# A change to a kernel

A Trainium2 kernel in raw Bass. Each change is traced through the code before it is run; then its result is given, and at the end why.

## The inputs

From the reference program:

~~~python
D_MODEL = 1024
BATCH = 1
SEQ = 256
DEPTH = 2
HEAD_DIM = 64
ROT_DIM = HEAD_DIM // 4
ROPE_THETA = 500000.0
NORM_EPS = 1e-6
Q_BLOCK = 128
D_FF = 2816
NEG_INF = -1e30
A_GROUPS = 4
A_CHUNK = 128
A_WIDTH = A_GROUPS * HEAD_DIM
B_HEADS = 12
B_KV_HEADS = 3
B_WIDTH = B_HEADS * HEAD_DIM
B_KV_WIDTH = B_KV_HEADS * HEAD_DIM
CMP_LEN = 32
CMP_STRIDE = 16
CMP_HIDDEN = 256
SLC_BLOCK = 64
SLC_TOPN = 8
WINDOW = 512
N_BRANCH = 3
FORCE_SCORE = 1e4
C_HEADS = 8
C_WIDTH = C_HEADS * HEAD_DIM
IDX_HEADS = 4
IDX_DIM = 32
IDX_ROT = IDX_DIM // 4
DSA_TOPK = 256
D_HEADS = 8
D_WIDTH = D_HEADS * HEAD_DIM
MOBA_BLOCK = 256
MOBA_TOPK = 3
EVEN_SPLITS = (2 * A_WIDTH, B_WIDTH) + (B_KV_WIDTH,) * 6 + (B_HEADS * N_BRANCH,)
ODD_SPLITS = (C_WIDTH, HEAD_DIM, HEAD_DIM, IDX_HEADS * IDX_DIM, IDX_DIM, IDX_HEADS, D_WIDTH, D_WIDTH, D_WIDTH)
EVEN_IN = sum(EVEN_SPLITS)
ODD_IN = sum(ODD_SPLITS)
MIX_OUT = A_WIDTH + B_WIDTH
N_EVEN = (DEPTH + 1) // 2
N_ODD = DEPTH // 2
RWKV_HEADS = 8
def setup_inputs(seed=0):
    out = dict(first_inputs(seed))
    for name, value in second_inputs(seed + 1).items():
        if name != "x":
            out[name + "_2"] = value
    return out
def setup_inputs(seed=0):
    import zlib
    import numpy as np
    out = dict(_drawn_inputs(seed))
    spreads = {}
    factors = {'rwkv_ln_g_2': 4.416,
     'rwkv_ln_b_2': 2.934,
     'vres_b_2': 81.53,
     'mla_q_norm_g_2': 8.0,
     'mla_kv_norm_g_2': 5.687,
     'mla_qk_norm_q_2': 8.0,
     'mla_qk_norm_k_2': 8.0,
     'gdn_norm_g_2': 3.225,
     'vres_mu_2': 8.0,
     'vres_down_2': 4.417,
     'vres_up_2': 4.374,
     'ple_norm_g_2': 2.668}
    for name, (base, spread) in spreads.items():
        noise = np.random.default_rng([zlib.crc32(name.encode()), seed]).standard_normal(out[name].shape)
        drawn = base * np.exp(spread * noise) if base else spread * noise
        out[name] = jnp.asarray(drawn.astype(out[name].dtype))
    for name, factor in factors.items():
        out[name] = (out[name] * factor).astype(out[name].dtype)
    return out
~~~

## The kernel

This version passes the check below. Parts that the changes do not touch are left out, as marked.

~~~python
from collections import namedtuple
from contextlib import ExitStack
import numpy as np
import concourse.bass as bass
from concourse import mybir
F32 = mybir.dt.float32
BF16 = mybir.dt.bfloat16
I32 = mybir.dt.int32
U32 = mybir.dt.uint32
ALU = mybir.AluOpType
ACT = mybir.ActivationFunctionType
AX = mybir.AxisListType.X
P = 128
S = 256
TB = S // P
D = 1024
KT = D // P
HD = 64
BANK = 512
GROUP = 256
# ... lines 21 to 23 left out
RING = 9 * UNIT
# ... lines 25 to 63 left out
    where, at = {}, 0
# ... lines 65 to 86 left out
    where, at = {}, 0
# ... lines 88 to 97 left out
    where, at = {}, 0
# ... lines 99 to 106 left out
    out, at = [], 0
# ... lines 108 to 119 left out
EVEN_CHUNKS = [512] * 4 + [420]
ODD_CHUNKS = [292] + [512] * 4
# ... lines 122 to 143 left out
NE, QUAD, BLOCK, ROUNDS, GROUPS = 8, 4, 32, 3, 14
# ... lines 145 to 158 left out
    for at, (group, kind, i) in enumerate(mixture_units()):
# ... lines 160 to 216 left out
class Program:
    def __init__(self, nc, inp, tables):
# ... lines 219 to 222 left out
        self.before = None
# ... lines 224 to 232 left out
        self.mean, self.rstd, self.warm = stats[:, 4:6], stats[:, 6:8], stats[:, 8:9]
# ... lines 234 to 240 left out
        self.psum = self.ctx.enter_context(nc.psum_tensor("psum", [P, 8, BANK], F32))
        self.x = self.x_sb[:].rearrange("p (b d) -> p b d", b=TB)
        self.xT = self.xT_sb[:].rearrange("p (k t) -> p k t", k=KT)
# ... lines 244 to 249 left out
        at, n = self.const_at[name]
        return self.consts[:, at:at + n]
    def col(self, name):
        at, n = self.col_at[name]
# ... lines 254 to 261 left out
        at, n = self.row_at[name]
# ... lines 263 to 268 left out
    def solo(self, engine, steps, loads=()):
# ... lines 270 to 275 left out
class Phase:
    def __init__(self, prog):
        self.prog = prog
# ... lines 279 to 289 left out
    def semaphore(self, name):
        s = self.ctx.enter_context(self.prog.nc.semaphore(f"{name}_{self.number}"))
        self.sems.append(s)
        return s
# ... lines 294 to 297 left out
        self.prog.before = self
class Steps:
    def __init__(self, eng, sem):
        self.eng, self.sem, self.n = eng, sem, 0
# ... lines 302 to 306 left out
class Arena:
    def __init__(self, prog, at=0):
        self.prog, self.at = prog, at
# ... lines 310 to 321 left out
class Weights:
    def __init__(self, prog, pieces):
        self.prog, self.pieces = prog, pieces
        self.arrived = {}
    def buffer(self, i):
        src, at = self.pieces[i]
        return self.prog.ring[:, at:at + src.shape[1]] if isinstance(at, int) else at
# ... lines 329 to 337 left out
    def wait(self, eng, i):
        eng.wait_ge(*self.arrived[i])
    def missing(self):
        return [i for i in range(len(self.pieces)) if i not in self.arrived]
def chunk_weights(prog, flat, widths, places, kt=KT):
    pieces, at = [], 0
# ... lines 344 to 347 left out
FFN_LAYOUTS = {
# ... lines 349 to 352 left out
def ffn_weights(prog, stream, first, total, layout):
    slots, sums = FFN_LAYOUTS[layout]
# ... lines 355 to 359 left out
    w.slots, w.sums, w.down = slots, sums, total + 1
    return w
def transposes(prog, sources, dst, width=P, gains=None):
    n = len(sources)
    banks = [(b, min(4, n - 4 * b)) for b in range(-(-n // 4))]
    with prog.phase() as ph:
        bank_full, emptied = ph.semaphore("bank_full"), [ph.semaphore("emptied_by_scalar"), ph.semaphore("emptied_by_vector")]
# ... lines 367 to 375 left out
        def empty(eng, which, scale):
# ... lines 377 to 394 left out
class Head:
    def __init__(self, prog, ph, xn, gain, scaled=True, rows=None, rstd=None):
        self.prog, self.xn, self.gain, self.scaled = prog, xn, gain, scaled
        self.rows, self.rstd = (prog.x, prog.rstd) if rows is None else (rows, rstd)
        self.piece_scaled, self.turned = ph.semaphore("piece_scaled"), ph.semaphore("turned")
        self.turned_by = [ph.semaphore("xT_by_scalar"), ph.semaphore("xT_by_vector")]
    def on_tensor(self, pe):
        prog = self.prog
# ... lines 403 to 415 left out
    def on_vector(self, dve):
        prog = self.prog
# ... lines 418 to 431 left out
        prog = self.prog
# ... lines 433 to 438 left out
class Tail:
    def __init__(self, prog, ph, junk, order=None):
        self.prog, self.junk = prog, junk
        self.order = order or [(b, n) for b in range(TB) for n in range(2)]
        self.added, self.squared = ph.semaphore("added"), ph.semaphore("squared")
        self.mean_ready, self.rooted, self.rstd_ready = (ph.semaphore(n) for n in ("mean_ready", "rooted", "rstd_ready"))
    def on_scalar(self, act):
        prog = self.prog
# ... lines 447 to 455 left out
    def on_vector(self, dve):
        prog = self.prog
        dve.wait_ge(self.squared, 2 * TB)
        dve.scalar_tensor_tensor(prog.mean, prog.ssq[:, :, 0], EPS, prog.ssq[:, :, 1], ALU.add, ALU.add)\
           .then_inc(self.mean_ready, 1)
        dve.wait_ge(self.rooted, 1)
        dve.reciprocal(prog.rstd, prog.mean).then_inc(self.rstd_ready, 1)
class TwoNorms:
    def __init__(self, prog, ph, junk, order, gain, rows):
        self.prog, self.junk, self.order, self.gain, self.rows = prog, junk, order, gain, rows
        self.added, self.squared = ph.semaphore("added"), ph.semaphore("squared")
        self.gained, self.gained_squared = ph.semaphore("gained"), ph.semaphore("gained_squared")
        self.means_ready, self.rooted, self.rstds_ready = (ph.semaphore(n) for n in ("means_ready", "rooted", "rstds_ready"))
    def on_scalar(self, act):
        prog = self.prog
# ... lines 471 to 490 left out
        prog = self.prog
        first, both = prog.two_means[:, 0:2], prog.two_means[:, 2:4]
# ... lines 493 to 502 left out
FIRST_ROWS, LAST_ROWS = ((0, 0), (0, 1)), ((1, 0), (1, 1))
# ... lines 504 to 506 left out
        last = pe.transpose(prog.psum[:, bank, k * P:(k + 1) * P], prog.x[:, b, n * BANK + k * P:n * BANK + (k + 1) * P], prog.ident)
# ... lines 508 to 512 left out
class Exit:
    def __init__(self, prog, ph, junk, gain, banks, norm=True):
        self.prog, self.junk, self.gain, self.banks, self.norm = prog, junk, gain, banks, norm
        self.added, self.squared = ph.semaphore("added"), ph.semaphore("squared")
        self.turned, self.copied = ph.semaphore("first_rows_turned"), ph.semaphore("first_rows_copied")
    def on_tensor(self, pe, i):
        pe.wait_ge(self.added, i + 1)
        turn_block(self.prog, pe, FIRST_ROWS[i], self.banks[i]).then_inc(self.turned, 1)
    def on_scalar(self, act):
        prog = self.prog
# ... lines 523 to 533 left out
class Entry:
    def __init__(self, prog, ph, junk, gain, banks, blocks=LAST_ROWS, norm=True):
        self.prog, self.junk, self.gain, self.banks, self.blocks, self.norm = prog, junk, gain, banks, blocks, norm
        self.turned, self.copied = ph.semaphore("rows_turned"), ph.semaphore("rows_copied")
        self.squared, self.mean_ready, self.rooted, self.ready = (
            ph.semaphore(n) for n in ("entry_squared", "entry_mean_ready", "entry_rooted", "entry_rstd_ready"))
    def on_tensor(self, pe):
        for block, bank in zip(self.blocks, self.banks):
            turn_block(self.prog, pe, block, bank).then_inc(self.turned, 1)
# ... lines 543 to 545 left out
    def on_vector(self, dve):
        for i, ((b, n), bank) in enumerate(zip(self.blocks, self.banks)):
            dve.wait_ge(self.turned, i + 1)
            to, of = self.prog.xT[:, 4 * n:4 * n + 4, b * P:(b + 1) * P], self.prog.psum[:, bank, :].rearrange("p (k t) -> p k t", k=4)
            if self.gain is None:
                dve.tensor_copy(to, of).then_inc(self.copied, 1)
            else:
                dve.tensor_tensor(to, of, spread(self.gain[:, 4 * n:4 * n + 4].unsqueeze(2), 4, P), ALU.mult).then_inc(self.copied, 1)
# ... lines 554 to 560 left out
    def mean_on_vector(self, dve):
        prog = self.prog
        dve.wait_ge(self.squared, len(self.blocks))
        dve.scalar_tensor_tensor(prog.mean, prog.ssq[:, :, 0], EPS, prog.ssq[:, :, 1], ALU.add, ALU.add).then_inc(self.mean_ready, 1)
    def invert_on_vector(self, dve):
        dve.wait_ge(self.rooted, 1)
        dve.reciprocal(self.prog.rstd, self.prog.mean).then_inc(self.ready, 1)
def stay_busy(prog, pe, bank, n):
    zeros = prog.const("zero").bitcast(BF16)[:, 0:P]
    for _ in range(n):
        pe.matmul(prog.psum[:, bank, :], zeros, spread(zeros.unsqueeze(1), 4, P), start=True, stop=True)
# ... lines 572 to 579 left out
POSTED = {name: i + 1 for i, name in enumerate(("u2", "v", "up1", "gate1", "hidden1", "up0", "hidden0"))}
def feed_forward(prog, weights, gain, factor=1.0, after=(), side=None, loads=None, meanwhile=None, fresh=False, exit_gain=None, then="rows", last_norm=None):
    total, psum, ring = FF_PAIRS, prog.psum, prog.ring
    mem = Arena(prog)
# ... lines 584 to 590 left out
    u2, v, first_gate, gate1, p1 = (mem.take(GROUP) for _ in range(5))
# ... lines 592 to 597 left out
        at = weights.slots[c % 3]
# ... lines 599 to 610 left out
    def hidden_of(g):
        blocks = {"11": hT[:, g, 0, :], "12": hT[:, g, 1, :], "21": hT[:, g, 2, :], "22": hT[:, g, 3, :]}
# ... lines 613 to 618 left out
    posted_at = lambda c, name: 7 * c + POSTED[name]
    with prog.phase() as ph:
        made, turned, acc_made, pair_used = (ph.semaphore(n) for n in ("made", "blocks_turned", "acc_made", "pair_used"))
        x_mixed_done, summed, posted, first_posted = (
            ph.semaphore(n) for n in ("x_mixed", "weights_summed", "posted", "first_gate"))
        mixed, down_summed, settled = (ph.semaphore(n) for n in ("hidden_mixed", "down_summed", "settled"))
        silu_ready, copied, p1_copied = (ph.semaphore(n) for n in ("silu_ready", "hidden_copied", "p1_copied"))
        entry = Entry(prog, ph, entry_junk, gain, (6, 7, 3, 4), FIRST_ROWS + LAST_ROWS if fresh else LAST_ROWS)
# ... lines 627 to 774 left out
        def _(dve):
# ... lines 776 to 804 left out
            def sums_behind(c, i):
                if c < total - 1:
                    sum_up(c + 1, i)
                else:
                    sum_down(0, i)
# ... lines 810 to 849 left out
            def finish(c):
# ... lines 851 to 855 left out
                dve.tensor_tensor(up[:, 0, :], u2, bank("P3"), ALU.add).then_inc(posted, 1)
                dve.wait_ge(posted, posted_at(c, "up0"))
                dve.scalar_tensor_tensor(up[:, 0, :], up[:, 0, :], prog.rstd[:, 0:1], silu[:, 0, :], ALU.mult, ALU.mult).then_inc(posted, 1)
                dve.wait_ge(posted, posted_at(c, "hidden0"))
                if c:
                    dve.wait_ge(copied, c)
# ... lines 862 to 870 left out
            for c in range(1, total):
# ... lines 872 to 879 left out
                else:
# ... lines 881 to 884 left out
                    sums_behind(c, 3)
# ... lines 886 to 892 left out
            for g in range(2, total):
                for i in range(4):
                    sum_down(g, i)
                if meanwhile and g == 3:
                    meanwhile.on_vector(dve)
                if side and g == 7:
                    side.mean_on_vector(dve)
                if side and g == 8:
                    side.invert_on_vector(dve)
# ... lines 902 to 908 left out
            add(0, 0, p1_wide).then_inc(settled, 1)
            wait_acc("P2")
            dve.wait_ge(settled, 1)
            add(0, 0, acc("P2")).then_inc(tail.added, 1)
            wait_acc("P6")
            dve.tensor_tensor(u2_wide, acc("P6"), p1_wide, ALU.add).then_inc(settled, 1)
            wait_acc("P5")
            add(0, 1, acc("P5")).then_inc(settled, 1)
            add(1, 1, acc("P5")).then_inc(settled, 1)
            dve.wait_ge(settled, 3)
            add(0, 1, u2_wide).then_inc(settled, 1)
            wait_acc("P3")
            dve.wait_ge(settled, 5)
# ... lines 922 to 927 left out
            dve.tensor_tensor(v_wide, acc("P7"), u2_wide, ALU.add).then_inc(settled, 1)
            dve.wait_ge(settled, 6)
            add(1, 1, v_wide).then_inc(tail.added, 1)
            add(1, 0, v_wide).then_inc(settled, 1)
# ... lines 932 to 934 left out
            dve.wait_ge(settled, 7)
# ... lines 936 to 942 left out
BLOCK_PRODUCTS = ("P1", "P2", "P5", "P6", "P3", "P7", "P4")
BLOCK_FACTORS = {"P1": ("11", "11"), "P2": ("12", "21"), "P3": ("S4", "22"), "P4": ("22", "T4"),
                 "P5": ("S1", "T1"), "P6": ("S2", "T2"), "P7": ("S3", "T3")}
class SevenProducts:
    def __init__(self, prog, ph, weights, lhsT, banks, mem, order=BLOCK_PRODUCTS):
        self.prog, self.weights, self.banks, self.order = prog, weights, banks, order
        low, high, half = slice(0, KT // 2), slice(KT // 2, KT), KT // 2
        w = [weights.buffer(c).rearrange("p (k n) -> p k n", k=KT) for c in range(2)]
# ... lines 951 to 956 left out
        self.mixed, self.summed, self.made = (ph.semaphore(n) for n in ("rows_mixed", "weights_summed", "blocks_made"))
    def bank(self, name):
        return self.prog.psum[:, self.banks[name], :]
    def wait_made(self, eng, name):
        eng.wait_ge(self.made, self.order.index(name) + 1)
    def mix_on_vector(self, dve, i):
        out, a, b, op = (("S1", "21", "22", ALU.add), ("S2", "S1", "11", ALU.subtract),
                         ("S4", "12", "S2", ALU.subtract), ("S3", "11", "21", ALU.subtract))[i]
        if i in (1, 2):
            dve.wait_ge(self.mixed, i)
        dve.tensor_tensor(self.a[out], self.a[a], self.a[b], op).then_inc(self.mixed, 1)
    def sum_on_vector(self, dve, i):
        out, a, b = (("T1", "12", "11"), ("T2", "22", "T1"), ("T3", "22", "12"), ("T4", "T2", "21"))[i]
        if i == 0:
            self.weights.wait(dve, 0)
            self.weights.wait(dve, 1)
        elif i in (1, 3):
            dve.wait_ge(self.summed, i)
        dve.tensor_tensor(self.w[out], self.w[a], self.w[b], ALU.subtract).then_inc(self.summed, 1)
    def on_tensor(self, pe, name, wait_rows=None, fresh=True):
# ... lines 977 to 981 left out
        else:
            self.weights.wait(pe, int(right[1]) - 1)
# ... lines 984 to 986 left out
            last = pe.matmul(self.bank(name), self.a[left][:, k, :], self.w[right][:, k, :], start=(fresh and k == 0), stop=(k == KT // 2 - 1),
                             skip_group_check=not fresh)
        last.then_inc(self.made, 1)
# ... lines 990 to 997 stand in the diff
        self.made, self.mixed, self.summed, self.p1_copied, self.posted, self.settled = (ph.semaphore(n) for n in (
            "blocks_made", "rows_mixed", "weights_summed", "p1_copied", "blocks_posted", "chunks_settled"))
    def order(self, c):
        return PRODUCTS if c else FIRST_PRODUCTS
    def made_at(self, c, name):
        return 7 * c + self.order(c).index(name) + 1
    def posted_at(self, c, name):
        return 1 if name == "c11" else 5 * c + 1 + CHUNK_POSTED.index(name)
    def half(self, c):
        return self.widths[c] // 2
# ... lines 1008 to 1012 left out
    def block(self, c, b, n):
        at = self.bases[c] + n * self.half(c)
        return self.z[:, b, at:at + self.half(c)]
    def factor(self, c, name):
# ... lines 1017 to 1029 stand in the diff
                pe.wait_ge(self.settled, 4 * (c - 1) + 2)
        elif name == "P6" and c:
            pe.wait_ge(self.posted, self.posted_at(c - 1, "c21"))
        elif name == "P5" and c:
            pe.wait_ge(self.posted, self.posted_at(c - 1, "c12"))
        elif name == "P7" and c:
            pe.wait_ge(self.posted, self.posted_at(c - 1, "v"))
        elif name == "P4":
            pe.wait_ge(self.posted, self.posted_at(c, "u2"))
        elif name == "P2" and c:
            pe.wait_ge(self.p1_copied, c + 1)
        elif name == "P3":
            pe.wait_ge(self.posted, self.posted_at(c, "c22"))
# ... lines 1043 to 1052 left out
    def copy_p1(self, act, c):
        act.wait_ge(self.made, self.made_at(c, "P1"))
        if c:
            act.wait_ge(self.posted, self.posted_at(c - 1, "u2"))
        act.activation(self.temps(c)[0][:, 0:self.half(c)], self.bank(c, "P1"), ACT.Copy).then_inc(self.p1_copied, 1)
    def settle(self, act, c, name, func=ACT.Copy):
        b, n = {"c22": (1, 1), "c11": (0, 0), "c21": (1, 0), "c12": (0, 1)}[name]
        to = of = self.block(c, b, n)
        if name == "c11" and c:
            act.wait_ge(self.made, self.made_at(c, "P2"))
            of = self.bank(c, "P1")
        else:
            act.wait_ge(self.posted, self.posted_at(c, name))
        act.activation(to, of, func, scale=self.prog.rstd[:, b:b + 1]).then_inc(self.settled, 1)
    def mix_on_vector(self, dve, i):
        out, a, b, op = (("S1", "21", "22", ALU.add), ("S2", "S1", "11", ALU.subtract),
                         ("S3", "11", "21", ALU.subtract), ("S4", "12", "S2", ALU.subtract))[i]
        if i in (1, 3):
            dve.wait_ge(self.mixed, i)
        dve.tensor_tensor(self.x[out], self.x[a], self.x[b], op).then_inc(self.mixed, 1)
# ... lines 1073 to 1079 stand in the diff
            dve.wait_ge(self.made, self.made_at(c - 1, ("P5", "P6", None, "P4")[i]))
        dve.tensor_tensor(self.factor(c, out), self.factor(c, a), self.factor(c, b), ALU.subtract).then_inc(self.summed, 1)
    def post(self, dve, c, name):
        h = self.half(c)
        p1, u2, v = (t[:, 0:h] for t in self.temps(c))
        if name == "u2":
            dve.wait_ge(self.made, self.made_at(c, "P6"))
            dve.wait_ge(self.p1_copied, c + 1)
            last = dve.tensor_tensor(u2, p1, self.bank(c, "P6"), ALU.add)
        elif name == "v":
            dve.wait_ge(self.made, self.made_at(c, "P7"))
            dve.wait_ge(self.posted, self.posted_at(c, "u2"))
            last = dve.tensor_tensor(v, self.bank(c, "P7"), u2, ALU.add)
        elif name == "c22":
            dve.wait_ge(self.made, self.made_at(c, "P5"))
            dve.wait_ge(self.posted, self.posted_at(c, "v"))
            last = dve.tensor_tensor(self.block(c, 1, 1), self.bank(c, "P5"), v, ALU.add)
        elif name == "c11":
# ... lines 1098 to 1100 left out
        elif name == "c21":
            dve.wait_ge(self.made, self.made_at(c, "P4"))
            last = dve.tensor_tensor(self.block(c, 1, 0), v, self.bank(c, "P4"), ALU.subtract)
        else:
            dve.wait_ge(self.made, self.made_at(c, "P3"))
            last = dve.tensor_tensor(self.block(c, 0, 1), u2, self.bank(c, "P3"), ALU.add)
        last.then_inc(self.posted, 1)
def add_projection(prog, weights, lhsT, junk, gain, mem, spare):
    p1, u2, v = (mem.take(BANK) for _ in range(3))
    with prog.phase() as ph:
        p1_copied, settled = ph.semaphore("p1_copied"), ph.semaphore("settled")
# ... lines 1112 to 1114 left out
        def _(pe):
            for name in BLOCK_PRODUCTS:
                seven.on_tensor(pe, name)
                if name == "P6":
                    tail.on_tensor(pe, 0)
                elif name == "P7":
                    pe.wait_ge(p1_copied, 1)
                    tail.on_tensor(pe, 1)
        @ph.block.scalar
        def _(act):
            seven.wait_made(act, "P1")
            act.activation(p1, seven.bank("P1"), ACT.Copy).then_inc(p1_copied, 1)
            tail.on_scalar(act)
        @ph.block.vector
        def _(dve):
# ... lines 1130 to 1132 left out
            seven.mix_on_vector(dve, 0)
            seven.sum_on_vector(dve, 0)
            seven.mix_on_vector(dve, 1)
            seven.sum_on_vector(dve, 1)
            seven.mix_on_vector(dve, 2)
            seven.sum_on_vector(dve, 2)
            seven.mix_on_vector(dve, 3)
            seven.sum_on_vector(dve, 3)
            dve.wait_ge(p1_copied, 1)
            add(0, 0, p1).then_inc(settled, 1)
            seven.wait_made(dve, "P2")
            dve.wait_ge(settled, 1)
            add(0, 0, seven.bank("P2")).then_inc(tail.added, 1)
            seven.wait_made(dve, "P5")
            add(0, 1, seven.bank("P5")).then_inc(settled, 1)
            add(1, 1, seven.bank("P5")).then_inc(settled, 1)
            seven.wait_made(dve, "P6")
            dve.tensor_tensor(u2, seven.bank("P6"), p1, ALU.add).then_inc(settled, 1)
            dve.wait_ge(settled, 4)
            add(0, 1, u2).then_inc(settled, 1)
            seven.wait_made(dve, "P3")
            dve.wait_ge(settled, 5)
            add(0, 1, seven.bank("P3")).then_inc(tail.added, 1)
            seven.wait_made(dve, "P7")
            dve.tensor_tensor(v, seven.bank("P7"), u2, ALU.add).then_inc(settled, 1)
            dve.wait_ge(settled, 6)
            add(1, 0, v).then_inc(settled, 1)
            add(1, 1, v).then_inc(tail.added, 1)
            seven.wait_made(dve, "P4")
            dve.wait_ge(settled, 7)
            add(1, 0, seven.bank("P4"), ALU.subtract).then_inc(tail.added, 1)
SCORE_SCALE = HD ** -0.5
class Group:
    def __init__(self, jobs, places, opens, hide=None, mask=None, gate=None, out=()):
        self.jobs, self.places, self.opens, self.hide, self.mask, self.gate, self.out = jobs, places, opens, hide, mask, gate, out
        self.half = len(jobs[0])
        self.count = 2 * self.half
        self.n = jobs[0][0][1].shape[1]
        self.keys, self.blocks = min(self.n, P), -(-self.n // P)
        self.banks = {bank for bank, at in places}
class OutputTurn:
    def __init__(self, source, dst):
        self.source, self.dst = source, dst
def attention(prog, groups, mem, plain=None):
# ... lines 1177 to 1179 left out
    least, sums = mem.take(4, 16), mem.take(4, 16)
    psum = prog.psum
# ... lines 1182 to 1190 left out
    with prog.phase() as ph:
# ... lines 1192 to 1257 left out
        def _(dve):
# ... lines 1259 to 1289 left out
            def empty(i, g):
                if g.out:
                    dve.wait_ge(product, i + 1)
                for dst, bank, n in g.out:
                    dve.tensor_copy(dst, psum[:, bank, 0:n * P].rearrange("p (k t) -> p k t", k=n)).then_inc(out_copied, 1)
# ... lines 1295 to 1341 left out
    at, n = prog.const_at["hide_halves"]
# ... lines 1343 to 1348 left out
        for at in range(0, pairs, per):
# ... lines 1350 to 1355 left out
class RopeTables:
    def __init__(self, prog):
        self.prog = prog
        n1, n2 = prog.const_at["freq"][1], prog.const_at["freq2"][1]
        self.n1, self.n = n1, n1 + n2
        prog.cos = prog.rope[:, 0:TB * self.n].rearrange("p (b f) -> p b f", b=TB)
        prog.sin = prog.rope[:, TB * self.n:2 * TB * self.n].rearrange("p (b f) -> p b f", b=TB)
# ... lines 1363 to 1365 left out
    def begin(self, ph):
        self.step, self.wrapped_angles, self.tables = ph.semaphore("rope_step"), ph.semaphore("wrapped_angles"), ph.semaphore("rope_tables")
    def on_vector(self, dve):
        prog, pos, angle, turns, r, wrapped, n, n1 = self.prog, self.pos, self.angle, self.turns, self.r, self.wrapped, self.n, self.n1
# ... lines 1370 to 1420 left out
def heads_of(z, at, n, width=HD):
# ... lines 1422 to 1424 left out
def even_mixer(prog, w_in, w_out, w_next, exit_gain):
    NH, NG = 12, 3
    PAIRS6 = NH // 2
    NC = 15
    KC, VC, Q5, A, KS, Q0, VS, VW, GL = 0, 256, 512, 640, 1152, 1536, 2176, 2368, 2560
    KPOS, FIRST = 1152, 6
    mem = Arena(prog)
# ... lines 1432 to 1436 left out
    ssq, scale, gates = mem.take(TB), mem.take(TB), mem.take(TB, 36)
# ... lines 1438 to 1440 left out
    blocks = mem.take(2, 16, HD)
    sums, hidden = mem.take(S), mem.take(2, P)
    k_cmp, v_cmp = mem.take(NG * NC), mem.take(NG, HD)
    squares = mem.take(256)
    weight_sums = [prog.ring[:, RING - 2048 + i * 1024:RING - 1024 + i * 1024].rearrange("p (k n) -> p k n", k=KT // 2) for i in range(2)]
    weight_sums.append(mem.take(KT // 2, GROUP))
    assert mem.at <= prog.arena_size - EVEN_WEIGHTS
    row_mixes = qT[:, 1:5].rearrange("p i r t -> p i (r t)").rearrange("p i (k t) -> p i k t", k=KT // 2)
# ... lines 1449 to 1457 left out
    psum = prog.psum
    raw_pair = lambda b, p: z[:, b, Q5:Q5 + P] if p == 5 else z[:, b, Q0 + p * P:Q0 + (p + 1) * P]
    rot_pair = lambda b, p: rot[:, b, (16 if p == 5 else 6 + 2 * p) * HD:(18 if p == 5 else 8 + 2 * p) * HD]
    with prog.phase() as ph:
        q5_moved, doubled, unturned, rotated = ph.semaphore("q5_moved"), ph.semaphore("doubled"), ph.semaphore("plain_copied"), ph.semaphore("rotated")
        turned = ph.semaphore("tiles_turned")
        turned_by = [ph.semaphore("copied_by_scalar"), ph.semaphore("copied_by_vector")]
        gathered = [ph.semaphore("keys_gathered"), ph.semaphore("values_gathered")]
        padded, summed, sums_copied, sums_turned, hid, made, copied = (
# ... lines 1467 to 1470 left out
        entry = Entry(prog, ph, entry_junk, prog.col("mix_norm0"), (6, 7))
        blocks_of = BlockedChunks(prog, ph, w_in, EVEN_CHUNKS, z, (0, A, KPOS, KPOS + 512, VS), weight_sums, row_mixes,
# ... lines 1473 to 1486 left out
        def _(pe):
            def chunk(c):
                for name in blocks_of.order(c):
                    blocks_of.on_tensor(pe, c, name)
                    if c == 3 and name == "P7":
                        turn_sums()
# ... lines 1493 to 1561 left out
        def _(act):
            def fill(f):
                act.wait_ge(turned, f + 1)
                act.activation(fill_to(f), psum[:, fill_bank(f), :], ACT.Copy, scale=-SCORE_SCALE if f >= 5 else 1.0)\
                   .then_inc(turned_by[0], 1)
            def settle(c, func=ACT.Copy):
                for name in ("c22", "c11", "c21", "c12"):
                    blocks_of.settle(act, c, name, func)
# ... lines 1570 to 1619 left out
        def _(dve):
            do = Steps(dve, step)
            def fill(f):
                dve.wait_ge(turned, f + 1)
                if f >= 5:
                    dve.tensor_scalar(fill_to(f), psum[:, fill_bank(f), :], -SCORE_SCALE, None, ALU.mult).then_inc(turned_by[1], 1)
                else:
                    dve.tensor_copy(fill_to(f), psum[:, fill_bank(f), :]).then_inc(turned_by[1], 1)
            def sums_behind(c, *which):
                for i in which:
                    if c < len(EVEN_CHUNKS):
                        blocks_of.sum_on_vector(dve, c, i)
            post = lambda c, *names: [blocks_of.post(dve, c, name) for name in names]
            blocks_of.sum_on_vector(dve, 0, 0)
            entry.on_vector(dve)
            dve.wait_ge(entry.copied, len(entry.blocks))
# ... lines 1636 to 1662 left out
            post(2, "u2", "v", "c22")
            sums_behind(3, 0, 1)
            post(2, "c21")
            sums_behind(3, 2, 3)
            post(2, "c12")
            dve.wait_ge(squared, TB)
            dve.tensor_scalar(ssq, ssq, EPS, None, ALU.add).then_inc(mean_ready, 1)
            dve.wait_ge(blocks_of.settled, 12)
# ... lines 1671 to 1676 left out
            post(3, "u2", "v", "c22")
            sums_behind(4, 0, 1)
            post(3, "c21")
            sums_behind(4, 2, 3)
            post(3, "c12")
            dve.wait_ge(made, 1)
            dve.tensor_copy(k_cmp, psum[:, 4, 0:NG * NC]).then_inc(copied, 1)
            dve.wait_ge(made, 2)
            dve.tensor_copy(v_cmp[0:NC], psum[0:NC, 5, 0:NG * HD].rearrange("p (g d) -> p g d", g=NG)).then_inc(copied, 1)
# ... lines 1686 to 1693 left out
            dve.wait_ge(blocks_of.settled, 16)
            rotate_to(do, prog, heads_of(z, KPOS + 512, 8), heads_of(rot, 8 * HD, 8), 0, 8, work, rotated, 3)
            post(4, "u2", "v", "c22", "c21", "c12")
# ... lines 1697 to 1703 left out
        def _(pool):
            plain = lambda v, at, n: v[:, :, at:at + n * HD].rearrange("p b (h d) -> p b h d", h=n)[:, :, :, 16:HD]
            for x in range(2):
                last = pool.memset(blocks[:, x, :, NG * NC:HD], 0.0)
            last.then_inc(padded, 1)
            first = z[:, :, 0:512].rearrange("p b (x n) -> p b x n", x=2)
            pool.wait_ge(blocks_of.settled, 4)
# ... lines 1711 to 1718 left out
            pool.wait_ge(blocks_of.settled, 12)
            pool.tensor_copy(plain(rot, 0, 8), plain(z, KPOS, 8)).then_inc(unturned, 1)
            pool.wait_ge(blocks_of.settled, 16)
# ... lines 1722 to 1751 left out
    mem = Arena(prog)
    add_projection(prog, w_out, oT, mem.take(2, BANK), exit_gain, mem, Arena(prog, o_end))
def odd_mixer(prog, w_in, w_out, w_next, exit_gain):
    NH, NI, ID, TOP = 8, 4, 32, 64
    QI, KI, WI, KC, VC, QD, KD, QC, VD = (0, 128, 160, 164, 228, 292, 804, 1316, 1828)
    mem = Arena(prog)
    z = mem.take(TB, 2340)
    o_end = mem.at
    work = mem.take(2 * TB * NH * 8)
    kc2, ki4 = mem.take(TB, 2, HD), mem.take(TB, NI, ID)
    small = mem.take(3, S)
    qiT, kiT, kcT = (small[:, i, :] for i in range(3))
    xn_at = mem.at
    heads_T = mem.take(3, 4, S)
    qdT, kdT, qcT = (heads_T[:, i] for i in range(3))
# ... lines 1767 to 1826 stand in the diff
                if b:
                    pe.wait_ge(rectified, 1)
                for h in range(NI):
                    rows = slice(h * ID, (h + 1) * ID)
# ... lines 1831 to 1838 stand in the diff
                for j in range(2):
                    f = 2 + 2 * i + j
# ... lines 1841 to 1848 stand in the diff
            if f == 0:
                return small[:, 0:2, :].rearrange("p i t -> p (i t)")
            if f == 1:
# ... lines 1852 to 1854 left out
        @ph.block.scalar
        def _(act):
            def fill(f):
# ... lines 1858 to 1884 stand in the diff
        def _(pool):
            pool.wait_ge(rotated, 3)
            pool.tensor_copy(kc2, spread(z[:, :, KC:KC + HD].unsqueeze(2), TB, 2, HD)).then_inc(doubled, 1)
            pool.tensor_copy(ki4, spread(z[:, :, KI:KI + ID].unsqueeze(2), TB, NI, ID)).then_inc(doubled, 1)
            pool.wait_ge(doubled, 2)
        @ph.block.vector
        def _(dve):
            do = Steps(dve, step)
            def fill(f):
                dve.wait_ge(turned, f + 1)
                n = S if f == 1 else 2 * S
                if f in QUERIES:
                    dve.tensor_scalar(fill_to(f), psum[:, fill_bank(f), 0:n], -SCORE_SCALE, None, ALU.mult).then_inc(turned_by[1], 1)
                else:
                    dve.tensor_copy(fill_to(f), psum[:, fill_bank(f), 0:n]).then_inc(turned_by[1], 1)
# ... lines 1900 to 1918 stand in the diff
                    w = z[:, b, WI + h:WI + h + 1]
                    if h == 0:
                        do(dve.tensor_scalar(score[:, b, 0:n], relu[b][:, h, :], w, None, ALU.mult))
# ... lines 1922 to 1924 left out
                do(dve.scalar_tensor_tensor(score[:, b, 0:n], score[:, b, 0:n], NI ** -0.5, hide(b), ALU.mult,
# ... lines 1926 to 1928 left out
                    do(dve.max(top, src))
                    do(dve.match_replace(picked[:, b, 0:n], top, src, -3e38))
                    src = picked[:, b, 0:n]
# ... lines 1932 to 1940 stand in the diff
    turned_o = Arena(prog, max(mem.at, o_end + SEVEN_SPARE))
    oT = turned_o.take(KT, S)
    out = lambda first: lambda b, at, n: oT[:, first + at:first + at + n, b * P:(b + 1) * P]
# ... lines 1944 to 1949 left out
    mem = Arena(prog)
# ... lines 1951 to 1961 left out
def chains(prog, layer, kept, o, merge_weights):
    r, g, psum = kept.r, kept.g, prog.psum
    at = prog.const_at["incl"][0]
# ... lines 1965 to 1975 left out
    blocks = [in_16(x_t[:, at:at + 4]) for at in (24, 28)]
    part, half, quarter = ([in_16(x_t[:, at:at + 4]), prog.arena[:, to * BANK:(to + 1) * BANK].rearrange("p (j t) -> p j t", j=16)]
                           for at, to in ((24, 4), (28, 3), (16, 1)))
    whole = r.ra[:, :, 0].rearrange("p i x t -> p i (x t)")
# ... lines 1980 to 2013 left out
    with prog.phase() as ph:
        r_scored, r_masked, gamma_sum, gamma_done, g_scored, g_masked, r_blocked, g_blocked, compact = (ph.semaphore(n) for n in (
            "r_scored", "r_masked", "gamma_sum", "gamma_done", "g_scored", "g_masked", "r_blocked", "g_blocked", "compact"))
        ready, repeated, weighted, stepped = (
            [ph.semaphore(f"{name}_{c}") for c in range(TB)] for name in ("xc_ready", "row_repeated", "row_weighted", "stepped"))
        expanded, turned, turned_copied, part_ready, first_32, second_32, first_64, second_64 = (ph.semaphore(n) for n in (
# ... lines 2020 to 2028 left out
        gate_sum, squashed = ph.semaphore("gate_sum"), ph.semaphore("squashed")
# ... lines 2030 to 2247 left out
            def fill(n):
                for _ in range(n):
                    gate_column(next(columns))
# ... lines 2251 to 2582 left out
class BranchMemory:
    def __init__(self, prog, layer):
        mem = Arena(prog)
# ... lines 2586 to 2594 left out
        mem.at = self.free_at + 16 * P
# ... lines 2596 to 2627 left out
        self.a_log, self.dt, self.sp, self.pos = early.take(NH8), early.take(NH8), early.take(TB, NH8), early.take(TB, NH8)
# ... lines 2629 to 2636 left out
        at = self.r_tok_at + 3 * BANK
# ... lines 2638 to 2642 left out
        ring.at = 12288
# ... lines 2644 to 2660 left out
def prepare(prog, layer, feat, tok, gain, kept, v_first, normed=None):
    NOPE, PE_W, QK = 64, 32, 96
    psum, ident, cols = prog.psum, prog.ident, prog.col
# ... lines 2664 to 2686 left out
    with prog.phase() as ph:
        head = Head(prog, ph, kept.xn, gain) if normed is None else Head(prog, ph, kept.xn, gain, rows=normed, rstd=prog.two_rstds[:, 2:4])
        rows_normed = ph.semaphore("rows_normed")
        slot_full, scaled, shifted, conv_step, conv_done, z_copied = (ph.semaphore(n) for n in (
            "slot_full", "tile_scaled", "tile_shifted", "conv_step", "conv_done", "z_copied"))
        mu_ready, squashed, lora_made, lora_taken, gate_made, gate_copied = (ph.semaphore(n) for n in (
# ... lines 2693 to 3235 left out
class RingMemory:
    def __init__(self, prog):
        self.prog, self.at = prog, 0
# ... lines 3239 to 3248 left out
class MergeWeights(Weights):
    def __init__(self, prog, layer, free_at):
# ... lines 3251 to 3254 left out
        flat, pieces, at = prog.inp[f"merge_w{layer}"], [], 0
# ... lines 3256 to 3260 left out
def join_branches(prog, layer, kept, o, weights, small_loads, next_pieces, exit_gain=None):
    r, g, psum, ident = kept.r, kept.g, prog.psum, prog.ident
# ... lines 3263 to 3277 left out
    scale = 96 ** -0.5
# ... lines 3279 to 3292 left out
    with prog.phase() as ph:
        scores, shifted, least_ready, probs, turned, product, inverse, taken = (ph.semaphore(n) for n in (
# ... lines 3295 to 3300 left out
        o_turned, merged_turned, bank_full = (ph.semaphore(n) for n in ("o_turned", "merged_turned", "bank_full"))
# ... lines 3302 to 3629 left out
    def __init__(self, prog, stream, gain, side):
        self.prog, self.stream, self.gain, self.side = prog, stream, gain, side
        self.mem = Arena(prog)
        self.router = self.mem.take(KT, NE)
    def slot(self, i):
        at = SLOT_AT[i % UNIT_SLOTS]
        return self.prog.ring[:, at:at + UNIT]
    def buffer(self, c):
        return self.prog.ring[:, SLOT_AT[2 * c]:SLOT_AT[2 * c] + 2 * UNIT]
    def wait(self, eng, c):
        pass
# ... lines 3641 to 3649 left out
        prog, stream, gain, side, mem, router, slot = (
            self.prog, self.stream, self.gain, self.side, self.mem, self.router, self.slot)
        psum = prog.psum
# ... lines 3653 to 3665 left out
        weight_sums = {"T1": prog.xT_sb[:].rearrange("p (j n) -> p j n", j=QUAD), "T4": mem.take(QUAD, BANK),
                       "T2": side.proj.rearrange("p i n -> p (i n)").rearrange("p (j n) -> p j n", j=QUAD)}
# ... lines 3668 to 3696 left out
            made, shared, done, ranked = (ph.semaphore(n) for n in ("made", "shared", "done", "ranked"))
# ... lines 3698 to 4073 left out
    def __init__(self, prog, layer):
        self.prog, self.layer, self.loaded = prog, layer, False
    def load_first(self, queue, mem):
        prog, layer = self.prog, self.layer
        flat = lambda v: v.rearrange("p a b -> p (a b)")
        self.pT, self.proj, self.loaded = mem.take(2, S), mem.take(2, D), True
# ... lines 4080 to 4083 left out
        self.ssq, self.scale = mem.take(TB, 2), mem.take(TB)
# ... lines 4085 to 4089 left out
        self.made, self.taken, self.summed, self.mean_ready, self.rooted, self.inverted, self.scaled = (
            ph.semaphore(n) for n in ("e_made", "e_taken", "e_summed", "e_mean_ready", "e_rooted", "e_inverted", "e_scaled"))
# ... lines 4092 to 4121 left out
        at = self.e[:, i // 2, i % 2 * BANK:(i % 2 + 1) * BANK]
# ... lines 4123 to 4127 left out
        act.activation(self.squares, at, ACT.Square, scale=float(D ** -0.5),
                       accum_out=self.ssq[:, i // 2, i % 2:i % 2 + 1]).then_inc(self.summed, 1)
    def mean_on_vector(self, dve):
        dve.wait_ge(self.summed, 2 * TB)
        dve.scalar_tensor_tensor(self.scale, self.ssq[:, :, 0], EPS, self.ssq[:, :, 1], ALU.add, ALU.add).then_inc(self.mean_ready, 1)
# ... lines 4133 to 4135 left out
    def invert_on_vector(self, dve):
        dve.wait_ge(self.rooted, 1)
        dve.reciprocal(self.scale, self.scale).then_inc(self.inverted, 1)
# ... lines 4139 to 4148 left out
        prog, e = self.prog, self.e
        p1, u2, v = (mem.take(BANK) for _ in range(3))
# ... lines 4151 to 4241 left out
    prog = Program(nc, inp, tables)
# ... lines 4243 to 4313 left out
~~~

## The check

Each version is built for the chip and then run in the instruction-level simulator with its race detector on. The run must end, and the outputs must be finite and agree with the reference within bounds. A version can fail by a data race, a semaphore race, a deadlock, NaN or inf, wrong values, a read of memory that it has not written, or a refusal by the build. The simulator fills memory that was never written with NaN and refuses most reads of bytes that still belong to an earlier tile. The race detector takes semaphore waits and drains, with what follows from them, as order. Queue order serves between TensorE's matmuls and transposes, except in the row-tile case below; on another engine it does not order a compute instruction's write after an earlier compute instruction's read, whatever the distance. It also counts as data races, when nothing orders them, two engines on one PSUM bank and 32-partition quadrant, reads included; two matmuls from different row tiles of one tiling mode into one bank and quadrant; and two Pool instructions in which different Q7 cores both read or both write the same 16 partitions, the cores being counted from each operand's start partition. A wait on an engine's compute instruction covers its earlier compute instructions. Most reads of SBUF or PSUM bytes last written under another tensor's name are refused, padding included.

## Change 1, to the kernel above

~~~diff
--- before.py
+++ after.py
@@ -990,8 +990,9 @@
 CHUNK_BANK = {"P1": 0, "P2": 0, "P6": 1, "P5": 2, "P3": 2, "P7": 3, "P4": 1}
 CHUNK_POSTED = (None, "u2", "v", "c22", "c21", "c12")
 class BlockedChunks:
-    def __init__(self, prog, ph, weights, widths, z, bases, sums, mixes, temps):
+    def __init__(self, prog, ph, weights, widths, z, bases, sums, mixes, temps, piece=0):
         self.prog, self.weights, self.widths, self.z, self.bases, self.sums, self.temps = prog, weights, widths, z, bases, sums, temps
+        self.piece = piece
         low, high = slice(0, KT // 2), slice(KT // 2, KT)
         self.x = {"11": prog.xT[:, low, 0:P], "12": prog.xT[:, high, 0:P], "21": prog.xT[:, low, P:S], "22": prog.xT[:, high, P:S]}
         self.x.update({f"S{i + 1}": mixes[:, i] for i in range(4)})
@@ -1017,13 +1018,13 @@
         h = self.half(c)
         if name in ("T1", "T2", "T4"):
             return self.sums[("T1", "T2", "T4").index(name)][:, :, 0:h]
-        w = self.weights.buffer(c).rearrange("p (k n) -> p k n", k=KT)
+        w = self.weights.buffer(self.piece + c).rearrange("p (k n) -> p k n", k=KT)
         i, j = {"11": (0, 0), "12": (0, 1), "21": (1, 0), "22": (1, 1), "T3": (0, 1)}[name]
         return w[:, i * KT // 2:(i + 1) * KT // 2, j * h:(j + 1) * h]
     def on_tensor(self, pe, c, name):
         left, right = BLOCK_FACTORS[name]
         if name == "P1":
-            self.weights.wait(pe, c)
+            self.weights.wait(pe, self.piece + c)
             if c == 1:
                 pe.wait_ge(self.posted, self.posted_at(0, "u2"))
             if c:
@@ -1073,7 +1074,7 @@
     def sum_on_vector(self, dve, c, i):
         out, a, b = (("T1", "12", "11"), ("T2", "22", "T1"), ("T3", "22", "12"), ("T4", "T2", "21"))[i]
         if i == 0:
-            self.weights.wait(dve, c)
+            self.weights.wait(dve, self.piece + c)
         elif i in (1, 3):
             dve.wait_ge(self.summed, 4 * c + i)
         if c and i != 2:
@@ -1767,60 +1768,63 @@
     relu = [mem.take(NI, P), mem.take(NI, S)]
     score, picked, top = mem.take(TB, S), mem.take(TB, S), mem.take(8)
     hide_all = mem.take(TB * S // 2).bitcast(BF16).rearrange("p (b n) -> p b n", b=TB)
+    weight_sums, row_mixes = [mem.take(KT // 2, GROUP) for _ in range(3)], mem.take(4, KT // 2, P)
+    temps = mem.take(3, GROUP)
     xn = Arena(prog, xn_at).take(TB, D)
     at = prog.const_at["zero"][0]
     hide = lambda b: prog.consts[:, at + P - b * P:at + S]
     psum = prog.psum
     starts = np.cumsum([0] + ODD_CHUNKS).tolist()
-    proj = lambda c, tb: psum[:, (2 * c + tb) % 4, 0:ODD_CHUNKS[c]]
     with prog.phase() as ph:
-        bank_full, z_ready, z_vector = ph.semaphore("bank_full"), ph.semaphore("z_by_scalar"), ph.semaphore("z_by_vector")
         rotated, doubled, turned = ph.semaphore("rotated"), ph.semaphore("doubled"), ph.semaphore("tiles_turned")
         turned_by = [ph.semaphore("copied_by_scalar"), ph.semaphore("copied_by_vector")]
         logits, rectified, step = ph.semaphore("logits"), ph.semaphore("rectified"), ph.semaphore("vector_step")
         entry = Entry(prog, ph, xn.rearrange("p b (i n) -> p (b i) n", i=2)[:, 0:2], prog.col("mix_norm1"), (6, 7))
+        blocks_of = BlockedChunks(prog, ph, w_in, ODD_CHUNKS[1:4], z, starts[1:4], weight_sums, row_mixes, lambda c: [temps[:, i, :] for i in range(3)], 1)
+        bank_full, z_ready = ph.semaphore("bank_full"), ph.semaphore("z_by_scalar")
         @ph.block.sync
         def _(sp):
             for i in w_in.missing():
                 if i >= 4:
-                    sp.wait_ge(bank_full, TB * (i - 3))
+                    sp.wait_ge(bank_full, TB)
                 w_in.start(sp, i)
-            sp.wait_ge(bank_full, TB * 4)
+            sp.wait_ge(blocks_of.made, 7 * 3)
             w_out.start(sp, 1)
-            sp.wait_ge(bank_full, TB * 5)
+            sp.wait_ge(bank_full, TB * 2)
             w_out.start(sp, 0)
             for i in range(3):
                 w_next.start(sp, i)
         @ph.block.tensor
         def _(pe):
-            def chunk(c):
+            def whole(c, banks):
                 w_in.wait(pe, c)
-                n = ODD_CHUNKS[c]
                 w = w_in.buffer(c).rearrange("p (k n) -> p k n", k=KT)
                 for tb in range(TB):
-                    if c == 2:
-                        pe.wait_ge((z_ready, z_vector)[tb], 1)
-                    elif c > 2:
-                        pe.wait_ge(z_ready, 2 * (c - 2) + tb)
+                    if c:
+                        pe.wait_ge(blocks_of.settled, 10)
+                        pe.wait_ge(blocks_of.posted, blocks_of.posted_at(2, "c21"))
                     for k in range(KT):
                         if c == 0 and tb == 1 and k % 4 == 0:
                             entry.wait_block(pe, (1, k // 4))
-                        last = pe.matmul(proj(c, tb), prog.xT[:, k, tb * P:(tb + 1) * P], w[:, k, :],
+                        last = pe.matmul(psum[:, banks[tb], 0:ODD_CHUNKS[c]], prog.xT[:, k, tb * P:(tb + 1) * P], w[:, k, :],
                                          start=(k == 0), stop=(k == KT - 1))
                     last.then_inc(bank_full, 1)
+            def chunk(c):
+                for name in blocks_of.order(c):
+                    blocks_of.on_tensor(pe, c, name)
             def turn(bank, sources):
                 for i, source in enumerate(sources):
                     for b in range(TB):
                         last = pe.transpose(psum[:, bank, i * S + b * P:i * S + (b + 1) * P], source(b), prog.ident)
                 last.then_inc(turned, 1)
             entry.on_tensor(pe)
+            whole(0, (5, 7))
             chunk(0)
-            chunk(1)
             pe.wait_ge(doubled, 2)
             pe.wait_ge(rotated, 3)
             turn(4, (lambda b: z[:, b, QI:QI + P], lambda b: ki4[:, b].rearrange("p h d -> p (h d)")))
             turn(5, (lambda b: kc2[:, b].rearrange("p x d -> p (x d)"),))
-            chunk(2)
+            chunk(1)
             pe.wait_ge(turned_by[0], 1)
             pe.wait_ge(turned_by[1], 1)
             for b in range(TB):
@@ -1831,8 +1835,8 @@
                     last = pe.matmul(psum[:, 4 + h, 0:(b + 1) * P], qiT[rows, b * P:(b + 1) * P],
                                      kiT[rows, 0:(b + 1) * P], start=True, stop=True)
                 last.then_inc(logits, 1)
-            chunk(3)
-            chunk(4)
+            chunk(2)
+            whole(4, (0, 1))
             pe.wait_ge(rectified, 2)
             for i, at in enumerate((QD, KD, QC)):
                 pe.wait_ge(rotated, 4 + i)
@@ -1841,8 +1845,7 @@
                     if f >= 6:
                         pe.wait_ge(turned_by[f % 2], (f - 4) // 2 + 1)
                     turn(4 + (f - 2) % 4, [lambda b, p=p: z[:, b, at + p * P:at + (p + 1) * P] for p in (2 * j, 2 * j + 1)])
-            pe.wait_ge(z_ready, 8)
-            stay_busy(prog, pe, 2, 4)
+            stay_busy(prog, pe, 3, 4)
         fill_bank = lambda f: 4 + f if f < 2 else 4 + (f - 2) % 4
         QUERIES = (2, 3, 6, 7)
         def fill_to(f):
@@ -1858,27 +1861,32 @@
                 act.wait_ge(turned, f + 1)
                 act.activation(fill_to(f), psum[:, fill_bank(f), :], ACT.Copy, scale=-SCORE_SCALE if f in QUERIES else 1.0)\
                    .then_inc(turned_by[0], 1)
-            def empty(c, tb):
-                act.wait_ge(bank_full, 2 * c + tb + 1)
-                act.activation(z[:, tb, starts[c]:starts[c + 1]], proj(c, tb), ACT.Copy, scale=prog.rstd[:, tb:tb + 1]).then_inc(z_ready, 1)
+            def settle(c, *names):
+                for name in names:
+                    blocks_of.settle(act, c, name)
             def rectify(b):
                 n = (b + 1) * P
                 act.wait_ge(logits, b + 1)
                 act.activation(relu[b], psum[:, 4:8, 0:n], ACT.Relu, scale=float(ID ** -0.5)).then_inc(rectified, 1)
+            def empty(c, banks):
+                for tb in range(TB):
+                    act.wait_ge(bank_full, TB * (c > 0) + tb + 1)
+                    act.activation(z[:, tb, starts[c]:starts[c + 1]], psum[:, banks[tb], 0:ODD_CHUNKS[c]], ACT.Copy,
+                                   scale=prog.rstd[:, tb:tb + 1]).then_inc(z_ready, 1)
             entry.on_scalar(act)
             act.wait_ge(entry.ready, 1)
-            empty(0, 0)
-            empty(1, 0)
-            empty(1, 1)
+            empty(0, (5, 7))
+            blocks_of.copy_p1(act, 0)
+            settle(0, "c22", "c11", "c21", "c12")
+            blocks_of.copy_p1(act, 1)
             fill(0)
-            empty(2, 0)
-            empty(2, 1)
+            settle(1, "c22", "c11", "c21")
             rectify(0)
             rectify(1)
-            empty(3, 0)
-            empty(3, 1)
-            empty(4, 0)
-            empty(4, 1)
+            settle(1, "c12")
+            blocks_of.copy_p1(act, 2)
+            settle(2, "c22", "c11", "c21", "c12")
+            empty(4, (0, 1))
             for f in (2, 4, 6):
                 fill(f)
         @ph.block.gpsimd
@@ -1900,19 +1908,7 @@
             def turn_angles(count, at, n, width, first, half):
                 v = heads_of(z, at, n, width)
                 rotate_to(do, prog, v, v, first, half, work, rotated, count)
-            entry.on_vector(dve)
-            entry.mean_on_vector(dve)
-            entry.invert_on_vector(dve)
-            dve.wait_ge(entry.ready, 1)
-            dve.wait_ge(bank_full, 2)
-            dve.tensor_scalar(z[:, 1, 0:starts[1]], proj(0, 1), prog.rstd[:, 1:2], None, ALU.mult).then_inc(z_vector, 1)
-            dve.wait_ge(z_ready, 1)
-            dve.wait_ge(z_vector, 1)
-            turn_angles(1, QI, NI, ID, 8, 4)
-            turn_angles(2, KI, 1, ID, 8, 4)
-            turn_angles(3, KC, 1, HD, 0, 8)
-            fill(1)
-            for b in range(TB):
+            def pick_keys(b):
                 n = (b + 1) * P
                 dve.wait_ge(rectified, b + 1)
                 for h in range(NI):
@@ -1932,9 +1928,46 @@
                 do(dve.tensor_scalar(picked[:, b, 0:n], src, -2e38, -BIG, ALU.is_lt, ALU.mult))
                 do(dve.tensor_scalar(picked[:, b, 0:n], src, BIG, None, ALU.add))
                 do(dve.tensor_tensor(hide_all[:, b, 0:n], picked[:, b, 0:n], hide(b), ALU.add))
-            for c, at in ((1, QD), (2, KD), (3, QC)):
-                dve.wait_ge(z_ready, 2 * c + 1)
-                turn_angles(3 + c, at, NH, HD, 0, 8)
+            def sums_behind(c, *which):
+                for i in which:
+                    blocks_of.sum_on_vector(dve, c, i)
+            post = lambda c, *names: [blocks_of.post(dve, c, name) for name in names]
+            entry.on_vector(dve)
+            dve.wait_ge(entry.copied, len(entry.blocks))
+            blocks_of.mix_on_vector(dve, 0)
+            entry.mean_on_vector(dve)
+            blocks_of.mix_on_vector(dve, 1)
+            entry.invert_on_vector(dve)
+            blocks_of.sum_on_vector(dve, 0, 0)
+            blocks_of.sum_on_vector(dve, 0, 1)
+            blocks_of.mix_on_vector(dve, 2)
+            blocks_of.mix_on_vector(dve, 3)
+            blocks_of.sum_on_vector(dve, 0, 2)
+            blocks_of.sum_on_vector(dve, 0, 3)
+            dve.wait_ge(z_ready, 2)
+            turn_angles(1, QI, NI, ID, 8, 4)
+            turn_angles(2, KI, 1, ID, 8, 4)
+            turn_angles(3, KC, 1, HD, 0, 8)
+            post(0, "c11", "u2", "v", "c22")
+            sums_behind(1, 0, 1)
+            post(0, "c21")
+            sums_behind(1, 2, 3)
+            post(0, "c12")
+            fill(1)
+            dve.wait_ge(blocks_of.settled, 4)
+            turn_angles(4, QD, NH, HD, 0, 8)
+            post(1, "u2", "v", "c22")
+            sums_behind(2, 0, 1)
+            post(1, "c21")
+            sums_behind(2, 2, 3)
+            post(1, "c12")
+            dve.wait_ge(blocks_of.settled, 8)
+            turn_angles(5, KD, NH, HD, 0, 8)
+            pick_keys(0)
+            post(2, "u2", "v", "c22", "c21", "c12")
+            dve.wait_ge(blocks_of.settled, 12)
+            turn_angles(6, QC, NH, HD, 0, 8)
+            pick_keys(1)
             for f in (3, 5, 7):
                 fill(f)
     half = lambda x: slice(x * HD, (x + 1) * HD)
~~~

### Trace

**Step 1. The hunks in order.**
- `BlockedChunks.__init__` gains `piece=0`, stored in `self.piece`.
- `factor`, `on_tensor` and `sum_on_vector` index weights by `self.piece + c`.
- `odd_mixer` memory: adds `weight_sums` (3 × 4×256), `row_mixes` (4×4×128) and `temps` (3×256). It drops `proj`, which used banks 0 to 3, and `z_vector`.
- Sync queue: piece 4 waits `bank_full` 2, `w_out` 1 waits `made` 21, `w_out` 0 waits `bank_full` 4.
- Tensor: `whole(0, (5, 7))`, blocked chunks 0 to 2, `whole(4, (0, 1))`. The closing `z_ready` wait goes; `stay_busy` moves from bank 2 to 3.
- Scalar: `settle`, `copy_p1` and `empty(c, banks)` replace the old `empty`.
- Vector: mixes, weight sums and posts are interleaved with rotations and `pick_keys`.

**Step 2. Indices.** `ODD_CHUNKS[1:4]` is 512, 512, 512 and `starts[1:4]` is 292, 804, 1316. These are QD, KD and QC. With `piece=1`, blocked chunk 0 takes piece 1 and chunk 2 takes piece 3. `whole(0)` covers columns 0 to 292 and `whole(4)` covers 1828 to 2340, so every column of z has one writer. The even mixer keeps `piece=0`.

**Step 3. Space.** The additions are 3072 + 2048 + 768 = 5888 words, 23,552 bytes per partition. `turned_o` starts at `max(mem.at, ...)`, so it follows them. The arena size is in left-out lines, and no total can be formed.

**Step 4. Ring reuse.** Does `w_out` 1 overwrite weights still in use? `made` 21 comes after all products of pieces 1 to 3. The vector sums of those pieces feed the products, and T3 is written into the "12" block, which only T1 and T3 use. T1's read of that block precedes T3's write, and T2's `dve.wait_ge(self.summed, 4 * c + i)` with i = 1 covers it. Piece 4 still waits for both row blocks of piece 0, as `TB * (4 - 3)` did.

**Step 5. First whole chunk, row block 0.** The entry is built with `(6, 7)` and default `LAST_ROWS = ((1, 0), (1, 1))`. `turn_block` therefore puts block (1,0) in bank 6 and block (1,1) in bank 7. `whole(0, (5, 7))` writes row block 0 to bank 5, which the entry does not use. No conflict arises there.

**Step 6. First whole chunk, row block 1.** It writes `psum[:, banks[tb], ...]` with `banks[1]` = 7. By hand: at k=0, `entry.wait_block(pe, (1, 0))`, then a matmul with `start=True` into bank 7, columns 0 to 291. Then k=1, 2, 3 follow. Only at k=4 comes `entry.wait_block(pe, (1, 1))`.

Who reads bank 7? `Entry.on_vector` at i=1 waits `self.turned` 2, then copies or multiplies `psum[:, 7, :]` into xT and increments `copied` to 2. The k=0 wait names block (1,0), the first in order, whose copy from bank 6 brings `copied` to 1.

Does anything else order the bank-7 read before the k=0 matmul? The matmuls of row block 0 wait on weights only; `c` is 0, so the `settled` and `posted` waits are skipped. Their duration is not an order. The semaphore at 1 says nothing of the second vector instruction. The body of `wait_block` is in left-out lines; its argument and its per-half calls show a wait for that block's copy. In the old code row block 1 went to bank 1, so this wait only had to protect xT.

The vector read of bank 7 and the tensor write of bank 7 are thus unordered, in the same partitions and columns. The Trainium skill's PSUM page says two engines on one bank and quadrant at once raise a collision and are not arbitrated. If the write did come first, xT would also receive wrong values.

**Step 7. Wait cycles.** Scalar does `copy_p1(1)` before `fill(0)`. Tensor reaches P1 of chunk 1 after `turn(4)` and `turn(5)`, which need `doubled` 2 and `rotated` 3, neither of which needs `fill(0)`. Logits need `fill(0)` and `fill(1)`; both are reached. `rectify(0)` follows logits 1 and releases logits 2. Vector's `settled` 8 needs `settle(1, "c12")`, which stands after `rectify(1)`, and no part of that needs vector beyond `post(1, "c12")`. Chunk 2's P1 needs `settled` 6, and scalar has reached 7 before rectifying. No cycle is found.

**Step 8. Temps.** `post(1, "u2")` overwrites u2, last read by `post(0, "c12")`. Between them stands `dve.wait_ge(blocks_of.settled, 4)`, whose fourth increment waits on posted c12. The same holds for chunk 2 with `settled` 8. p1 is rewritten after the `posted` u2 wait in `copy_p1`.

**Step 9. Last chunk and other banks.** `settled` 10 is c22 and c11 of chunk 2, so bank 0 is free. Posted c21 is 5·2+1+4 = 15, which covers P6 and P4 in bank 1. It also covers v, so bank 3 is free for `stay_busy`. Bank 5 is reused by `turn(5)` after `rotated` 3, which follows `z_ready` 2. `empty(4)` waits `bank_full` 3 and 4, which matches.

**Step 10. Weighing.** The only fault found is in step 6: the start of row block 1 in bank 7 is ordered after the bank-6 copy but not after the bank-7 copy. A detector that works by waits should report it however the timing falls. Arena space is the lesser, unresolved risk. The forecast is a data race on PSUM bank 7.

Verdict before the run: it fails with a data race (chance of passing: 9 in 100).

### Result

The version failed with a data race.

~~~text
PsumBankConflict: PSUM bank conflict (core 0): PE WRITE(psum) and the earlier DVE READ(psum) both use PSUM bank 7, partitions 0-31, and nothing orders them: the earlier instruction is DVE instruction #935 and engine PE is only synchronized with DVE instructions through #934.
Prior Instruction I-6521 : DVE TensorTensor wait:S[rows_turned_7]>=2 out=[dt.float32@xT_norm_set+1152:[[2048, 128], [256, 4], [1, 128]]] in=[dt.float32@psum_set+3584:[[4096, 128], [1, 512]], dt.float32@columns_set+28:[[298, 128], [1, 4], [0, 128]]] op=AluOpType.mult  update:S[rows_copied_7]++1
Current Instruction I-6240 :  PE Matmult wait:S[rows_copied_7]>=1 out=[dt.float32@psum_set+3584:[[4096, 128], [1, 292]]] in=[dt.float32@ring_set+8192:[[18432, 128], [1, 292]], dt.float32@xT_norm_set+128:[[2048, 128], [1, 128]]] start_tensor_calc=True stop_tensor_calc=False tile_size=(128, 128) tile_position=(0, 0) 
~~~

## Trying a fix

Step 6 found this fault. `rows_copied_7` at 1 covers DVE #934, the bank-6 copy; #935, waiting `rows_turned_7` 2, reads bank 7, where the matmul writes 292 columns. The matmul must wait for `entry.copied` 2; keeping bank 7 rests on no unprinted bank choice.

~~~diff
--- before.py
+++ after.py
@@ -1804,4 +1804,6 @@
                         pe.wait_ge(blocks_of.settled, 10)
                         pe.wait_ge(blocks_of.posted, blocks_of.posted_at(2, "c21"))
+                    elif tb:
+                        pe.wait_ge(entry.copied, len(entry.blocks))
                     for k in range(KT):
                         if c == 0 and tb == 1 and k % 4 == 0:
~~~

The count of 2 covers both vector copies, so the first matmul of row block 1 follows the bank-7 read. Vector makes those copies first, after transposes already issued, so no wait cycle arises. No space or bank changes. The first fault may hide another: the banks of chunk 0 and the scalar side of the entry rest on left-out lines, and the new interleaving has not yet run past this point. A pass is still the likelier outcome. Chance of passing: 77 in 100.

The patched version passed the check.

The run confirms the added wait, with the buffers and waits left as they were; the patched version was not run on a chip. The patch cures the fault. It gives up the overlap of k = 0 to 3 with block (1,1)'s copy. "Must wait" holds only while row block 1 stays in bank 7: by the printed lines the existing wait covers the vector copy out of bank 6. "Rests on no unprinted bank choice" is false: chunk 0's `self.bank(c, ...)` has a left-out body.

## Why change 1 failed

The rule comes from the Trainium skill's PSUM page: two engines on one bank and quadrant at once are not arbitrated, raise an error, and can return wrong read data. The write therefore needs a wait that covers the copy out of that very bank, by its own count or through a later instruction. Before the change, `proj(0, 1)` placed row block 1 in bank 1, away from the entry's banks, so the per-half waits had only xT to protect. On a chip the error and the wrong data arise when the two accesses overlap in time; whether they would here was not run.

The trace in hindsight. Step 6 decided it.
Step 2 has one false phrase: "every column of z has one writer". Columns 292 to 1827 are written by vector in `post` (c11 of later chunks aside, whose source is a bank), and then by scalar in `settle`; rotations also rewrite parts of z.
The other recomputed numbers hold: 5888 words, `settled` 6, 7 and 10, `posted` 15, `bank_full` 3 and 4.
Step 3's arena total and the body of `wait_block` rested on left-out lines. The message confirms the wait's value of 1. The patched version passes with the same buffers, so space suffices and no deadlock follows.

To carry over. When matmul output moves into a PSUM bank that an earlier stage still drains, check that what is awaited before the first matmul covers the copy that empties that very bank; a wait for a neighbouring block's operand copy may cover only a different bank.
